# A change to a kernel

A Trainium2 kernel in raw Bass. Each change is traced through the code before it is run; then its result is given, and at the end why.

## The inputs

From the reference program:

~~~python
D_MODEL = 1024
BATCH = 1
SEQ = 1024
DEPTH = 1
CHUNK = 64
ATTN_HEAD_DIM = 64
ATTN_HEADS = (D_MODEL // 2) // ATTN_HEAD_DIM
ATTN_WIDTH = ATTN_HEADS * ATTN_HEAD_DIM
LEFT_CHUNKS = 8
BAND_CHUNKS = LEFT_CHUNKS + 1
REL_CLIP = 128
DN_HEAD_DIM = 128
DN_HEADS = (D_MODEL - ATTN_WIDTH) // DN_HEAD_DIM
DN_WIDTH = DN_HEADS * DN_HEAD_DIM
CONV_K = 4
FFN_HIDDEN = -(-8 * D_MODEL // (3 * 256)) * 256
IN_COLS = 3 * ATTN_WIDTH + 4 * DN_WIDTH + 2 * DN_HEADS
EPS = 1e-6
kernel_name = 'hymba_chunked_attn_gated_deltanet_block'
_drawn_inputs = setup_inputs
def setup_inputs(seed: int = 0) -> dict:
    key = jax.random.key(seed)
    ks = jax.random.split(key, 17)
    f32 = jnp.float32
    def nrm(k, shape, scale):
        return jax.random.normal(k, shape, f32) * scale
    def gain(k, n):
        return 1.0 + 0.01 * jax.random.normal(k, (DEPTH, n), f32)
    x = jax.random.normal(ks[0], (BATCH, SEQ, D_MODEL), f32)
    dt = jnp.exp(jax.random.uniform(ks[9], (DEPTH, DN_HEADS), f32, math.log(1e-3), math.log(1e-1)))
    return {
        'x': x,
        'norm_mix_g': gain(ks[1], D_MODEL),
        'w_in': nrm(ks[2], (DEPTH, D_MODEL, IN_COLS), D_MODEL ** -0.5),
        'attn_q_norm_g': gain(ks[3], ATTN_HEAD_DIM),
        'attn_k_norm_g': gain(ks[4], ATTN_HEAD_DIM),
        'rel_bias': nrm(ks[5], (DEPTH, 2 * REL_CLIP + 1, ATTN_HEADS), 0.1),
        'attn_out_norm_g': gain(ks[6], ATTN_WIDTH),
        'conv_w': nrm(ks[7], (DEPTH, CONV_K, 3 * DN_WIDTH), CONV_K ** -0.5),
        'a_log': jnp.log(jax.random.uniform(ks[8], (DEPTH, DN_HEADS), f32, 1.0, 16.0)),
        'dt_bias': dt + jnp.log(-jnp.expm1(-dt)),
        'dn_out_norm_g': gain(ks[10], DN_HEAD_DIM),
        'w_out': nrm(ks[11], (DEPTH, D_MODEL, D_MODEL), D_MODEL ** -0.5),
        'norm_ffn_g': gain(ks[12], D_MODEL),
        'w_gate': nrm(ks[13], (DEPTH, D_MODEL, FFN_HIDDEN), D_MODEL ** -0.5),
        'w_up': nrm(ks[14], (DEPTH, D_MODEL, FFN_HIDDEN), D_MODEL ** -0.5),
        'w_down': nrm(ks[15], (DEPTH, FFN_HIDDEN, D_MODEL), FFN_HIDDEN ** -0.5),
    }
def setup_inputs(seed=0):
    import zlib
    import numpy as np
    out = dict(_drawn_inputs(seed))
    spreads = {}
    factors = {'norm_mix_g': 4.31,
     'attn_q_norm_g': 7.999,
     'attn_k_norm_g': 8.0,
     'attn_out_norm_g': 64.0,
     'dn_out_norm_g': 31.357,
     'norm_ffn_g': 34.616,
     'rel_bias': 8.0}
    for name, (base, spread) in spreads.items():
        noise = np.random.default_rng([zlib.crc32(name.encode()), seed]).standard_normal(out[name].shape)
        drawn = base * np.exp(spread * noise) if base else spread * noise
        out[name] = __import__('jax').numpy.asarray(drawn.astype(out[name].dtype))
    for name, factor in factors.items():
        out[name] = (out[name] * factor).astype(out[name].dtype)
    return out
~~~

## The kernel

This version passes the check below. Parts that the changes do not touch are left out, as marked.

~~~python
from contextlib import ExitStack
import numpy as np
import concourse.bass as bass
from concourse import mybir
F32 = mybir.dt.float32
F32R = mybir.dt.float32r
ACT = mybir.ActivationFunctionType
ALU = mybir.AluOpType
ds = bass.ds
P = 128
T = 1024
D = 1024
NT = T // P
KT = D // P
HALF = 512
CHUNK = 64
DHA = 64
NHA = 8
# ... lines 19 to 26 left out
NF = FFN // P
# ... lines 28 to 31 left out
Q0, K0, V0, DQ0, DK0, DV0, Z0, NPROJ = 0, 4, 8, 12, 16, 20, 24, 28
U_GATES, U_TILE = 0, 1
U_OUT = U_TILE + NPROJ
N_UNITS = U_OUT + KT
# ... lines 36 to 39 left out
NPF = NF // 2
GATE, UP = 0, 1
ORDER = (1, 5, 7, 6, 2, 3, 4)
FIRST_PAIR = ((0, 1), (1, 1), (0, 2), (1, 2), (0, 5), (1, 5), (0, 7), (1, 7), (0, 6), (1, 6), (0, 3), (1, 3), (0, 4), (1, 4))
# ... lines 44 to 51 stand in the diff
DOWN_RAW_AT = {1: 0, 2: 2, 3: 3}
DOWN_ORDER = (1, 6, 2, 5, 7, 3, 4)
# ... lines 54 to 59 stand in the diff
             {"v_sum": 1, "u_sum": 2, "h11": 3, "c12": 4, "c22": 5, "h12": 6, "h22": 7, "c21": 8, "h21": 9,
              "sum_1": 10, "sum_3": 11, "sum_2": 12, "sum_4": 13})
# ... lines 62 to 64 left out
def dve_count(u, step, p):
    return len(DVE_STEPS[u]) * p + (DVE_STEPS if p else DVE_STEPS_0)[u][step]
S_DVE = {name: n + 1 for n, name in enumerate((
# ... lines 68 to 73 left out
def ge(eng, sem, value):
    if isinstance(value, int) and value <= 0:
        return
    eng.wait_ge(sem, value)
def at(t, per=1, plus=0):
    i, off = t
    return off * per + plus if i is None else i * (2 * per) + (off * per + plus)
def wait_apart(eng, sem, value, passed):
    if isinstance(value, int):
        ge(eng, sem, value)
    else:
# ... lines 85 to 91 stand in the diff
        def sem(name):
            return ctx.enter_context(nc.semaphore(name))
# ... lines 94 to 99 left out
        gq_col = sb("gq_col", [P, 1])
        gk_col = sb("gk_col", [P, 1])
# ... lines 102 to 117 left out
        def overlapped(*layouts):
            got = []
            for layout in layouts:
                with ExitStack() as stack:
                    got.append([sb(n, s, d, stack) for n, s, d in layout])
            return got
# ... lines 124 to 130 left out
        RAW, RAWG = raw_l[0], rawg_l[0]
        (split_l, hb_l) = overlapped([("SPLIT", [P, 2, 2, D], F32R)], [("HB", [P, 8, HALF], F32)])
        ctx.enter_context(nc.sbuf_tensor("region_split", [P, 4 * D], F32))
        SPLIT, HB = split_l[0], hb_l[0]
# ... lines 135 to 142 left out
        with ExitStack() as stack:
            HT = sb("HT", [P, 2, KT, T], F32R, stack)
# ... lines 145 to 151 stand in the diff
        DG, DB, KS, EX, DD, BR, PP, WT, VNEW, OSQ, ORS, STATE, NL, KB, VBD, IN, QD, KD, UT, TT = dna
# ... lines 153 to 165 stand in the diff
        PROJ = proj_l[0]
        LO, X2, HI, gain_ffn_bc, FXN, FJUNK = late_l
# ... lines 168 to 176 stand in the diff
        JUNK = PROJ[:, 16, :]
        EXT = PROJ[:, 15, :]
        ones, ones_pair = PROJ[:, 14, 0:P], PROJ[:, 14, P:2 * P]
# ... lines 180 to 182 left out
        ps = ctx.enter_context(nc.psum_tensor("ps", [P, 8, HALF], F32))
# ... lines 184 to 191 left out
        raw_in = [sem("raw_in0"), sem("raw_in1")]
        hi_done, split_done, unit_used = sem("hi_done"), sem("split_done"), sem("unit_used")
        nrm = {w: {n: sem(f"norm_{w}_{n}") for n in
# ... lines 195 to 199 left out
        def bank_pair(slot, base=0):
            b = base + 2 * slot
            return ps[:, b:b + 2, :]
        def unit_dma(sp, j, slot):
            sp.dma_start(RAW[:, slot, :], units[j, :, :] if isinstance(j, int)
                         else units[ds(j, 1), :, :].rearrange("u p n -> (u p) n")).then_inc(raw_in[slot], 16)
        def unit_split(pool, slot, turn, used, j, dst=None):
# ... lines 207 to 242 left out
        def columns_unit(pe, slot, bank, right, first=0, end=T):
# ... lines 244 to 254 left out
        def row_products(pe, bank, left, unit, first=True, last=True):
# ... lines 256 to 268 left out
        G = {n: sem("gate_" + n) for n in ("in", "act", "dve", "cum")}
        S = {n: sem("dn_" + n) for n in
             ("diag", "ks", "rows", "ex", "br", "exl", "sub", "pre", "dec", "qd", "gram", "in", "db", "nl", "turned",
              "kb", "kd", "vb", "u_masked", "u_first", "u_turned", "t_first", "wt_mm", "wt",
              "new_mm", "new", "out_mm", "kv_mm", "st", "osq", "osum", "oln", "ors", "of", "mixed")}
# ... lines 274 to 283 stand in the diff
            nt = min(qb + 1, BAND)
            return qb, s, nt, qb + 1 - nt
        def heads(bank):
# ... lines 287 to 299 left out
        def proj_banks(j):
            return PROJ[:, ds(j, 1), :].rearrange("p a (b c) -> p (a b) c", c=HALF)
        def out_bank(t):
            return 2 * t if t < 4 else 2 * (t % 2)
# ... lines 304 to 310 stand in the diff
                        ("s32", 0), ("add", 7), ("scale", 7)]
# ... lines 312 to 316 left out
        with nc.Block() as block:
            def down_load(sp, q):
                x, p = DOWN[q]
                i = DOWN_ORDER[x]
                s = q % RAWS
                if q >= RAWS:
# ... lines 323 to 336 stand in the diff
                    sp.dma_start(XIN[:, m, :], x[m * P:(m + 1) * P, :]).then_inc(x_in[m], 16)
                    if m == 1:
                        unit_dma(sp, 0, 0)
                    if m == 3:
                        unit_dma(sp, 1, 1)
                for half in range(2):
                    sp.dma_start(gq_col[half * 64:(half + 1) * 64, :], gain_q).then_inc(small_in, 16)
                    sp.dma_start(gk_col[half * 64:(half + 1) * 64, :], gain_k).then_inc(small_in, 16)
                sp.dma_start(gdn_col[:, :], gain_dn).then_inc(small_in, 16)
                sp.dma_start(gain_att_col[:, :], gain_att).then_inc(small_in, 16)
# ... lines 347 to 356 stand in the diff
                sp.wait_ge(S["qd"], NT)
# ... lines 358 to 360 left out
                for j in range(2 * ((U_OUT + 3) // 2), N_UNITS):
# ... lines 362 to 368 stand in the diff
                        F["kept_a" if t < 4 else "kept_b" if t < 6 else "raw_d_free"], 16)
# ... lines 370 to 394 stand in the diff
                        for t in range(NT):
                            sp.dma_start((XRA if t < 4 else XRB)[:, t % 4, :], kept[t * P:(t + 1) * P, :]).then_inc(R["x_in"], 16)
                    down_load(sp, q)
# ... lines 398 to 407 left out
            def dn_pool(pool, t):
# ... lines 409 to 427 left out
                pool.tensor_tensor(UT[:, p, :, :], NL[:, p, :, :], over_heads(level_mask[:, 0, :]),
                                   ALU.mult).then_inc(S["u_masked"], 1)
                pool.wait_ge(S["u_masked"], at(t, 1, 1))
                pool.tensor_tensor(UT[:, p, :, :], UT[:, p, :, :], over_heads(ident[:, :]),
                                   ALU.add).then_inc(S["u_first"], 1)
                wait_apart(pool, S["out_mm"], at(t, 1, 1), passed_pool)
# ... lines 434 to 461 stand in the diff
            def down_b(q, part):
                s = q % SLOTS
                return S324[:, s // 4, part, s % 4, :]
# ... lines 465 to 471 left out
            def _(pool):
# ... lines 473 to 525 left out
                for k in range(2, KT):
# ... lines 527 to 532 left out
                    if k == 4:
# ... lines 534 to 565 stand in the diff
                                       ALU.subtract).then_inc(R["b_lo"], 1)
# ... lines 567 to 658 left out
            def s1_act(act, m):
                act.wait_ge(F["s_dve"], S_DVE[f"s1_{m}"])
                act.activation(HI[:, 0:4, m * P:(m + 1) * P], X2[:, m - 4, HALF:T].rearrange("p (k c) -> p k c", c=P),
                               ACT.Copy).then_inc(F["s_act"], 1)
            def s_act(act, k, two):
                act.wait_ge(F["s_dve"], S_DVE[f"s{(3, 2, 4)[k]}_{two}"])
# ... lines 665 to 678 stand in the diff
                if i == 1:
                    act.wait_ge(F["prod"], n + 1)
                    if p:
                        act.wait_ge(B[u]["dve"], dve_count(u, "c21", p - 1))
                    act.activation((UV0, UV1)[u][:, 0, :], bank, ACT.Copy).then_inc(B[u]["act"], 1)
                if i == 5:
                    act.wait_ge(F["prod"], n + 1)
                    if p:
                        act.wait_ge(B[u]["dve"], dve_count(u, "c22", p - 1))
# ... lines 688 to 703 stand in the diff
                product_act(act, n)
            def down_act(act, q):
                x, p = DOWN[q]
                if q >= SLOTS:
# ... lines 708 to 714 stand in the diff
                act.activation(down_b(q, 0), RAB[:, q % RAWS, 1, :], ACT.Copy).then_inc(R["hi"], 1)
            def block_passed(eng, q):
                x, p = DOWN[q]
                if p == NPF - 1:
                    eng.wait_ge(R["done"], 4 * (x + 1))
# ... lines 720 to 726 left out
            def _(act):
# ... lines 728 to 772 left out
                def dn_qk_tile(t):
                    conv_tile(act, t, proj_tile(at(t)), lambda: side_scale(act, back(t, 1), back(t, 5), 1))
# ... lines 775 to 784 stand in the diff
                                   scale=taps[:, j - DQ0, CONV - 1:CONV]).then_inc(conv_first, 1)
                    if j == DV0:
                        side_scale(act, (None, DV0 - 1), (None, DV0 - 5), 1)
# ... lines 788 to 854 left out
                for step, m in FFN_NORM_ACT:
# ... lines 856 to 864 left out
                    else:
                        weight_cast(act, m)
# ... lines 867 to 885 stand in the diff
                down_act(act, 0)
                step_act(act, NPROD - 3)
# ... lines 888 to 912 left out
            def conv_taps(dve, t):
                dve.wait_ge(conv_first, at(t, 1, 1 - DQ0))
                for d in range(1, CONV):
                    y = PROJ[:, ds(at(t), 1), d:T].rearrange("p a c -> p (a c)")
                    if d > 1:
                        dve.wait_ge(conv_tap, at(t, 2, d - 1 - 2 * DQ0))
                    dve.scalar_tensor_tensor(
# ... lines 920 to 925 stand in the diff
                ge(dve, S["in"], at(t))
                dve.tensor_tensor(DD[:, :, :], heads(4), over_cols(tile_cols(gcum, at(t))),
                                  ALU.subtract).then_inc(S["sub"], 1)
# ... lines 929 to 1003 left out
            def part_dve(dve, m):
                dve.wait_ge(nrm["ffn"]["hi"], m + 1)
                bank = ps[:, 5 + 2 * (m % 2), :]
                dve.tensor_tensor(X2[:, m - 4, HALF:T], bank, X2[:, m - 4, 0:HALF], ALU.add).then_inc(F["s_dve"], 1)
# ... lines 1008 to 1021 left out
                dve.tensor_tensor(w, a_part(0, 0, two), w, ALU.subtract).then_inc(F["s_dve"], 1)
                dve.wait_ge(F["s_dve"], S_DVE[f"s3half_{two}"])
                dve.tensor_tensor(w, w, a_part(1, 0, two), ALU.add).then_inc(F["s_dve"], 1)
# ... lines 1025 to 1027 left out
                dve.tensor_tensor(w, w, a_part(0, 0, two), ALU.subtract).then_inc(F["s_dve"], 1)
                dve.wait_ge(F["s_dve"], S_DVE[f"s2half_{two}"])
                dve.tensor_tensor(w, w, a_part(1, 0, two), ALU.subtract).then_inc(F["s_dve"], 1)
# ... lines 1031 to 1033 left out
                dve.tensor_tensor(w, a_part(0, 4, two), w, ALU.subtract).then_inc(F["s_dve"], 1)
                dve.wait_ge(F["s_dve"], S_DVE[f"s4half_{two}"])
                dve.tensor_tensor(w, w, a_part(1, 4, two), ALU.add).then_inc(F["s_dve"], 1)
# ... lines 1037 to 1040 left out
            def product_dve(dve, n):
                p, u, i = PRODUCTS[n]
                bank = ps[:, 4 * u + BANK_AT[i], :]
                U, V = (UV0, UV1)[u][:, 0, :], (UV0, UV1)[u][:, 1, :]
                if i == 7:
                    dve.wait_ge(F["prod"], n + 1)
                    dve.wait_ge(B[u]["act"], act_count(u, "v", p))
                    dve.tensor_tensor(V, bank, V, ALU.add).then_inc(B[u]["dve"], 1)
                if i == 6:
                    dve.wait_ge(F["prod"], n + 1)
                    dve.wait_ge(B[u]["act"], act_count(u, "u", p))
                    dve.tensor_tensor(U, bank, U, ALU.add).then_inc(B[u]["dve"], 1)
# ... lines 1053 to 1093 stand in the diff
                dve.wait_ge(F["down_t"], 4 * p + 1)
                dve.tensor_tensor(RAWD[:, 1, :], RAWD[:, 3, :], RAWD[:, 1, :], ALU.subtract).then_inc(F["down_t"], 1)
                dve.wait_ge(F["down_t"], 4 * p + 2)
                dve.tensor_tensor(RAWD[:, 3, :], RAWD[:, 3, :], RAWD[:, 0, :], ALU.subtract).then_inc(F["down_t"], 1)
                dve.wait_ge(F["down_t"], 4 * p + 3)
                dve.tensor_tensor(RAWD[:, 2, :], RAWD[:, 2, :], RAWD[:, 3, :], ALU.subtract).then_inc(F["down_t"], 1)
# ... lines 1100 to 1120 left out
            def _(dve):
# ... lines 1122 to 1153 left out
                dve.scalar_tensor_tensor(out=gstep[:, :, :], in0=gstep[:, :, :], scalar=-1.0,
                                         in1=alog_row[:, :].unsqueeze(1).to_broadcast([P, NT, NHD]),
                                         op0=ALU.mult, op1=ALU.mult).then_inc(G["dve"], 1)
                dve.tensor_scalar(gq_col[:, :], gq_col[:, :], float(DHA) ** -0.5, None, ALU.mult).then_inc(J["q_gain"], 1)
                dve.wait_ge(J["q_gain"], 1)
                def attention_qk(t, gain):
# ... lines 1160 to 1173 stand in the diff
                                        ).then_inc(G["dve"], 1)
                conv_taps(dve, (None, DQ0))
# ... lines 1176 to 1182 left out
                dve.scalar_tensor_tensor(out=nbeg[:, :, :], in0=nbeg[:, :, :], scalar=-1.0, in1=beta[:, :, :],
                                         op0=ALU.mult, op1=ALU.mult).then_inc(G["dve"], 1)
                side_split(dve, (None, DQ0), (None, DQ0 - 4))
                def dn_qk(t, scale, split=True):
                    conv_taps(dve, t)
# ... lines 1188 to 1198 stand in the diff
                        conv_taps(dve, (None, j))
                        side_back(dve, j - 1)
                side_back(dve, DV0 + 3)
# ... lines 1202 to 1204 left out
                with dve.Fori(0, NPAIR // 2) as i:
                    dve.tensor_copy(KA[:, 0, :], proj_tile(i * 2 + K0)).then_inc(J["q"], 1)
                    dve.tensor_copy(QB[:, 0, :], proj_tile(i * 2 + Q0)).then_inc(J["q"], 1)
                    for u in range(2 * NU + 3):
# ... lines 1209 to 1215 left out
                        if u < 2 * NU:
                            slot = u // NU
# ... lines 1218 to 1448 left out
            def dn_pe(pe, t, before, after):
# ... lines 1450 to 1463 left out
                for lv in range(1, LEVELS):
# ... lines 1465 to 1482 left out
                    for c in range(2):
# ... lines 1484 to 1488 left out
                        for h in range(2):
                            if lv < LEVELS - 1:
                                bank, left, right = 2 * c + 1, UT[:, p, 2 * c + h, :], PP[:, 2 * c + h, :]
                            else:
                                bank, left, right = 2 * c, PP[:, 2 * c + h, :], UT[:, p, 2 * c + h, :]
# ... lines 1494 to 1510 left out
            def left_block(i, part, k):
                if i in (3, 6, 7):
                    return S324[:, {7: 0, 6: 1, 3: 2}[i], part, k, :]
                t, cols = (HI, LO)[part], slice(0, HALF) if i in (1, 2) else slice(HALF, T)
                return t[:, k + (4 if i in (2, 4) else 0), cols]
            def product_pe(pe, n):
                p, u, i = PRODUCTS[n]
                bank = 4 * u + BANK_AT[i]
# ... lines 1519 to 1539 left out
                if i == 4:
                    pe.wait_ge(B[u]["dve"], dve_count(u, "v_sum", p))
# ... lines 1542 to 1548 stand in the diff
            def down_pe(pe, q):
                x, p = DOWN[q]
                i = DOWN_ORDER[x]
                bank = 4 if i in (6, 5, 3) else 0
# ... lines 1553 to 1699 left out
def kernel(x, norm_mix_g, w_in, attn_q_norm_g, attn_k_norm_g, rel_bias, attn_out_norm_g, conv_w, a_log, dt_bias,
# ... lines 1701 to 1721 left out
    args = {n: nc.dram_tensor(n, a.shape, F32, kind="ExternalInput").ap() for n, a in arrays.items()}
    bias_ext = nc.dram_tensor("bias_ext", (NHA, 6 * P), F32, kind="Internal").ap()
# ... lines 1724 to 1732 stand in the diff
~~~

## The check

Each version is built for the chip and then run in the instruction-level simulator with its race detector on. The run must end, and the outputs must be finite and agree with the reference within bounds. A version can fail by a data race, a semaphore race, a deadlock, NaN or inf, wrong values, a read of memory that it has not written, or a refusal by the build. The simulator fills memory that was never written with NaN and refuses most reads of bytes that still belong to an earlier tile. The race detector takes semaphore waits and drains, with what follows from them, as order. Queue order serves between TensorE's matmuls and transposes, except in the row-tile case below; on another engine it does not order a compute instruction's write after an earlier compute instruction's read, whatever the distance. It also counts as data races, when nothing orders them, two engines on one PSUM bank and 32-partition quadrant, reads included; two matmuls from different row tiles of one tiling mode into one bank and quadrant; and two Pool instructions in which different Q7 cores both read or both write the same 16 partitions, the cores being counted from each operand's start partition. A wait on an engine's compute instruction covers its earlier compute instructions. Most reads of SBUF or PSUM bytes last written under another tensor's name are refused, padding included.

## Change 1, to the kernel above

~~~diff
--- before.py
+++ after.py
@@ -44,8 +44,22 @@
 PRODUCTS = [(0, u, i) for u, i in FIRST_PAIR] + [(p, u, i) for p in range(1, NPF) for u in (GATE, UP) for i in ORDER]
 PLACE = {key: n for n, key in enumerate(PRODUCTS)}
 NPROD = len(PRODUCTS)
-RING = 4
-RAW_AT = {1: 0, 5: 0, 6: 0, 2: 1, 4: 1, 7: 2, 3: 3}
+RING, BLOCKS = 7, 8
+RAW_AT = {1: 0, 2: 1, 3: 3}
+SUM_AT = {5: 0, 4: 1, 7: 2, 6: 3}
+QUADS = [(p, u) for p in range(NPF) for u in range(2)]
+QUAD_BUFS, QUAD_LAG, DOWN_LAG = 3, 4, 15
+QUADS_OF = {}
+for _j in range(16):
+    for _n in range(2 if _j % 2 and _j < 12 else 1):
+        QUADS_OF.setdefault(_j, []).append(sum(map(len, QUADS_OF.values())))
+NQUAD = len(QUADS)
+def quad_count(k):
+    return 16 * (k // QUAD_BUFS + 1)
+def quads_before(slot):
+    return len(range(slot, NQUAD, QUAD_BUFS)) if slot < QUAD_BUFS else 0
+def block_count(n):
+    return 16 * (quads_before(n % RAWS) + n // RAWS + 1)
 BANK_AT = {1: 0, 2: 0, 6: 1, 5: 2, 3: 2, 7: 3, 4: 3}
 HID_AT = {1: 0, 2: 1, 4: 2, 5: 3, 6: 4, 7: 5, 3: 6}
 DOWN_AT = {5: 0, 7: 1, 4: 2, 6: 3}
@@ -54,6 +68,8 @@
 DOWN = [(x, p) for x in range(len(DOWN_ORDER)) for p in range(NPF)]
 NDOWN = len(DOWN)
 SLOTS, RAWS = 8, 4
+def down_in_count(q):
+    return 16 * (quads_before(q % RAWS) + len(range(q % RAWS, NPROD, RAWS)) + 2 * (q // RAWS + 1))
 ACT_STEPS = ({"u": 1, "v": 2, "g11": 3, "g12": 4, "g22": 5, "g21": 6}, {"u": 1, "v": 2})
 ACT_STEPS_0 = ({"u": 1, "g11": 2, "v": 3, "g12": 4, "g22": 5, "g21": 6}, {"u": 1, "v": 2})
 DVE_STEPS = ({"v_sum": 1, "u_sum": 2, "c12": 3, "c22": 4, "c21": 5},
@@ -85,7 +101,7 @@
         eng.wait_ge(sem, value)
         eng.sem_inc(passed, 1)
 def hymba_block(nc, x, units, gain_mix, gain_q, gain_k, bias_rev, gain_att, conv_w, a_log, dt_bias,
-                gain_dn, gain_ffn, w_gate, w_up, w_down, bias_ext, bias_rows, kept, hidden, down_t, out):
+                gain_dn, gain_ffn, w_gate, w_up, w_down, bias_ext, bias_rows, kept, hidden, down_t, sums, out):
     with ExitStack() as ctx:
         def sb(name, shape, dt=F32, stack=ctx):
             return stack.enter_context(nc.sbuf_tensor(name, shape, dt))
@@ -145,7 +161,7 @@
         (att, dna, outs, ffn1, ffn2) = overlapped(
             att_layout, dn_layout,
             [("WO", [P, KT - 2, 2, D], F32R)],
-            [("S324", [P, 3, 2, 4, HALF], F32R), ("WR", [P, RING, 2, HALF], F32R)],
+            [("S324", [P, 3, 2, 4, HALF], F32R), ("WR", [P, 4, 2, HALF], F32R)],
             [("pad_s", [P, 2, 2, 4, HALF], F32), ("UVD", [P, 2, 4, HALF], F32)])
         ctx.enter_context(nc.sbuf_tensor("region1", [P, 2 * KT * T], F32))
         _, QB, KA, VB, BIAS, SX, PT = att
@@ -153,13 +169,15 @@
         WO = outs[0]
         S324, WR = ffn1
         UVD = ffn2[1]
-        (proj_l, late_l, mix_l, sq_l, uv_l, rawu_l, xr_l) = overlapped(
+        (proj_l, late_l, mix_l, sq_l, uv_l, wx_l, hb1_l, rawu_l, xr_l) = overlapped(
             [("PROJ", [P, NPROJ, T], F32)],
             [("LO", [P, KT, T], F32R), ("X2", [P, NT, T], F32), ("HI", [P, KT, T], F32R), ("gain_ffn_bc", [P, T], F32),
              ("FXN", [P, 2, T], F32), ("FJUNK", [P, T], F32)],
             [("MIX", [P, KT, T], F32)],
             [("pad_sq", [P, DV0 + 2, T], F32), ("SQS", [P, 2, T], F32R)],
             [("pad_uv", [P, 3 * KT + 1, T], F32), ("UV1", [P, 2, HALF], F32)],
+            [("pad_wx", [P, 3 * KT + 1, T], F32), ("WX", [P, RING - 4, 2, HALF], F32R)],
+            [("pad_hb", [P, KT, T], F32), ("HB1", [P, 8, HALF], F32)],
             [("pad_raw", [P, KT, T], F32), ("RAB", [P, RAWS, 2, HALF], F32), ("RAWU", [P, 4, HALF], F32),
              ("RAWD", [P, 4, HALF], F32)],
             [("pad_x", [P, 4, T], F32), ("XRA", [P, 4, T], F32), ("pad_y", [P, 12, T], F32), ("XRB", [P, 4, T], F32)])
@@ -168,9 +186,13 @@
         MIX = mix_l[0]
         SQS = sq_l[1]
         UV1 = uv_l[1]
+        WX, HB1 = wx_l[1], hb1_l[1]
         RAB, RAWU, RAWD = rawu_l[1:]
         XRA, XRB = xr_l[1], xr_l[3]
         ctx.enter_context(nc.sbuf_tensor("region2", [P, NPROJ * T], F32))
+        def quad(k):
+            b = 16 + 2 * (k % QUAD_BUFS)
+            return PROJ[:, b:b + 2, :].rearrange("p a (b c) -> p (a b) c", c=HALF)
         XIN = PROJ[:, 20:28, :]
         gain_mix_bc = PROJ[:, 19, :]
         XN = PROJ[:, 17:19, :]
@@ -274,10 +296,11 @@
         C = [{n: sem(f"dn_half{c}_{n}") for n in ("p_mm", "p", "t_mm", "t", "u_mm", "u")} for c in range(2)]
         mix_hi, mix_lo = sem("mix_hi"), sem("mix_lo")
         F = {n: sem("ffn_" + n) for n in
-             ("raw_d", "kept_a", "kept_b", "raw_d_free", "cast", "lo", "prod", "sum_g", "sum_u", "s_dve", "s_act", "h_out", "down_t")}
+             ("raw_d", "kept_a", "kept_b", "raw_d_free", "cast", "lo", "prod", "sums", "sums_out", "s_dve", "s_act", "down_t")}
+        h_out = [sem("ffn_h_out0"), sem("ffn_h_out1")]
         B = [{n: sem(f"ffn_{'gu'[u]}_{n}") for n in ("act", "dve")} for u in range(2)]
         R = {n: sem("down_" + n) for n in ("hi", "a_lo", "b_lo", "block", "done", "copied", "x", "x_in")}
-        ab_in = [sem(f"down_raw_in{i}") for i in range(RAWS)]
+        block_in = [sem(f"block_in{i}") for i in range(RAWS)]
         NU = 2 * NT
         def unit_of(w):
             qb, s = TILE_ORDER[w // 2], w % 2
@@ -304,7 +327,7 @@
         HTP = (HT[:, 0, :, :], HT[:, 1, :, :])
         FFN_NORM_ACT = [("stats", 0), ("stats", 1), ("stats", 2), ("stats", 3), ("hi", 0), ("hi", 1), ("stats", 4),
                         ("hi", 2), ("hi", 3), ("stats", 5), ("part", 4), ("cast", 0), ("part", 5), ("stats", 6), ("s1", 4),
-                        ("s1", 5), ("cast", 1), ("cast", 2), ("stats", 7)]
+                        ("s1", 5), ("cast", 1), ("cast", 2), ("cast", 3), ("stats", 7)]
         FFN_NORM_DVE = [("add", 0), ("add", 1), ("add", 2), ("add", 3), ("scale", 0), ("scale", 1), ("add", 4),
                         ("lo", 0), ("scale", 2), ("lo", 1), ("scale", 3), ("add", 5), ("lo", 2), ("scale", 4),
                         ("lo", 3), ("scale", 5), ("add", 6), ("part", 4), ("scale", 6), ("part", 5), ("s1", 4), ("s1", 5),
@@ -323,14 +346,40 @@
                     sp.wait_ge(R["a_lo"], q - RAWS + 1)
                     sp.wait_ge(R["b_lo"], q - RAWS + 1)
                 else:
-                    sp.wait_ge(F["s_dve"], S_DVE["s4lo_1"])
-                sp.wait_ge(F["h_out"], 16 * (p + 1))
-                sp.dma_start(RAB[:, s, 0, :], hidden[p, :, HID_AT[i], :]).then_inc(ab_in[s], 16)
+                    sp.wait_ge(F["cast"], NPROD)
+                    sp.wait_ge(h_out[1], 16 * (NPF // 2))
+                sp.wait_ge(h_out[p % 2], 16 * (p // 2 + 1))
+                sp.dma_start(RAB[:, s, 0, :], hidden[p, :, HID_AT[i], :]).then_inc(block_in[s], 16)
                 if i in DOWN_AT:
                     sp.wait_ge(F["raw_d_free"], 32 + 16 * (p + 1))
-                    sp.dma_start(RAB[:, s, 1, :], down_t[p, :, DOWN_AT[i], :]).then_inc(ab_in[s], 16)
+                    sp.dma_start(RAB[:, s, 1, :], down_t[p, :, DOWN_AT[i], :]).then_inc(block_in[s], 16)
                 else:
-                    sp.dma_start(RAB[:, s, 1, :], w_down[p, :, DOWN_RAW_AT[i], :]).then_inc(ab_in[s], 16)
+                    sp.dma_start(RAB[:, s, 1, :], w_down[p, :, DOWN_RAW_AT[i], :]).then_inc(block_in[s], 16)
+            def quad_load(sp, k):
+                p, u = QUADS[k]
+                sp.dma_start(quad(k), (w_gate, w_up)[u][p]).then_inc(block_in[k % QUAD_BUFS], 16)
+            def quad_store(sp, k):
+                p, u = QUADS[k]
+                sp.wait_ge(F["sums"], 3 * (k + 1))
+                sp.dma_start(sums[p, u], quad(k)).then_inc(F["sums_out"], 16)
+                if k + QUAD_BUFS < NQUAD:
+                    sp.wait_ge(F["sums_out"], 16 * (k + 1))
+                    quad_load(sp, k + QUAD_BUFS)
+            def block_load(sp, n):
+                p, u, i = PRODUCTS[n]
+                if n >= BLOCKS:
+                    sp.wait_ge(F["lo"], n - BLOCKS + 1)
+                if n >= RAWS:
+                    sp.wait_ge(F["cast"], n - RAWS + 1)
+                src = (w_gate, w_up)[u][p, :, RAW_AT[i], :] if i in RAW_AT else sums[p, u, :, SUM_AT[i], :]
+                sp.dma_start(raw_block(n), src).then_inc(block_in[n % RAWS], 16)
+            def raw_block(n):
+                return (RAWG, RAWU)[n % BLOCKS // 4][:, n % 4, :]
+            def weights(n):
+                s = n % RING
+                return WR[:, s, :, :] if s < 4 else WX[:, s - 4, :, :]
+            def hid(p):
+                return (HB, HB1)[p % 2]
             @block.sync
             def _(sp):
                 for m in range(NT):
@@ -347,10 +396,15 @@
                 sp.dma_start(taps[:, :, :], conv_w).then_inc(small_in, 16)
                 sp.dma_start(alog_row[:, :], a_log.partition_broadcast(P)).then_inc(small_in, 16)
                 sp.dma_start(dtb_row[:, :], dt_bias.partition_broadcast(P)).then_inc(small_in, 16)
-                with sp.Fori(1, (U_OUT + 3) // 2) as i:
-                    for slot in range(2):
-                        sp.wait_ge(split_done, i * 2 + (slot - 1))
-                        unit_dma(sp, i * 2 + slot, slot)
+                for j in range(2, 2 * ((U_OUT + 3) // 2)):
+                    sp.wait_ge(split_done, j - 1)
+                    unit_dma(sp, j, j % 2)
+                    if j == 3:
+                        sp.wait_ge(nrm["inp"]["turned"], NT)
+                        for k in range(QUAD_BUFS):
+                            quad_load(sp, k)
+                    for k in QUADS_OF.get(j - QUAD_LAG, ()):
+                        quad_store(sp, k)
                 sp.wait_ge(A["mix"], 4)
                 for m in range(4):
                     sp.dma_start(X2[:, m, :], x[m * P:(m + 1) * P, :]).then_inc(x_in[m], 16)
@@ -362,7 +416,9 @@
                     sp.wait_ge(split_done, j - 1)
                     unit_dma(sp, j, j % 2)
                 sp.wait_ge(split_done, N_UNITS)
-                sp.dma_start(RAWG[:, :, :], w_gate[0]).then_inc(raw_in[GATE], 16)
+                sp.wait_ge(F["sums_out"], 16 * NQUAD)
+                for n in range(4):
+                    block_load(sp, n)
                 for t in range(NT):
                     sp.wait_ge(rows_added, t + 1)
                     sp.dma_start(kept[t * P:(t + 1) * P, :], X2[:, t, :]).then_inc(
@@ -370,25 +426,25 @@
                     if t == 6:
                         sp.wait_ge(nrm["ffn"]["xn"], 6)
                         sp.wait_ge(F["kept_b"], 32)
-                        sp.dma_start(RAWU[:, :, :], w_up[0]).then_inc(raw_in[UP], 16)
-                for p in range(NPF):
-                    if p == 0:
-                        sp.wait_ge(nrm["ffn"]["xn"], NT)
-                    sp.wait_ge(F["raw_d_free"], 32 + 16 * p)
-                    sp.dma_start(RAWD[:, :, :], w_down[p]).then_inc(F["raw_d"], 16)
-                    if p + 1 < NPF:
-                        sp.wait_ge(F["lo"], PLACE[p, GATE, 4] + 1)
-                        sp.dma_start(RAWG[:, :, :], w_gate[p + 1]).then_inc(raw_in[GATE], 16)
-                    sp.wait_ge(F["down_t"], 4 * (p + 1))
-                    sp.dma_start(down_t[p], RAWD[:, :, :]).then_inc(F["raw_d_free"], 16)
-                    if p + 1 < NPF:
-                        sp.wait_ge(F["lo"], PLACE[p, UP, 4] + 1)
-                        sp.dma_start(RAWU[:, :, :], w_up[p + 1]).then_inc(raw_in[UP], 16)
-                    else:
-                        for q in range(SLOTS):
-                            down_load(sp, q)
-                    sp.wait_ge(B[UP]["dve"], dve_count(UP, "sum_4", p))
-                    sp.dma_start(hidden[p], HB[:, 0:7, :]).then_inc(F["h_out"], 16)
+                        for n in range(4, BLOCKS):
+                            block_load(sp, n)
+                sp.wait_ge(nrm["ffn"]["xn"], NT)
+                for n in range(BLOCKS, NPROD + DOWN_LAG):
+                    if n < NPROD:
+                        block_load(sp, n)
+                    for p in range(NPF):
+                        if n == PLACE[p, GATE, 2] + DOWN_LAG - 10:
+                            sp.wait_ge(F["raw_d_free"], 32 + 16 * p)
+                            sp.dma_start(RAWD[:, :, :], w_down[p]).then_inc(F["raw_d"], 16)
+                        if n == PLACE[p, GATE, 2] + DOWN_LAG:
+                            sp.wait_ge(F["down_t"], 4 * (p + 1))
+                            sp.dma_start(down_t[p], RAWD[:, :, :]).then_inc(F["raw_d_free"], 16)
+                        if n == PLACE[p, UP, 4] + DOWN_LAG:
+                            if p == NPF - 1:
+                                for q in range(SLOTS):
+                                    down_load(sp, q)
+                            sp.wait_ge(B[UP]["dve"], dve_count(UP, "sum_4", p))
+                            sp.dma_start(hidden[p], hid(p)[:, 0:7, :]).then_inc(h_out[p % 2], 16)
                 for q in range(SLOTS, NDOWN):
                     if q == 16:
                         sp.wait_ge(F["prod"], NPROD)
@@ -434,28 +490,10 @@
                 wait_apart(pool, S["ex"], at(t, 1, 1), passed_pool)
                 pool.tensor_tensor(QD[:, p, :, :], PROJ[:, DQ0:DQ0 + NHD, tokens(t)], EX[:, :, :],
                                    ALU.mult).then_inc(S["qd"], 1)
-            def raw_block(u, k):
-                return (RAWG, RAWU)[u][:, k, :]
-            def weight_lo(pool, p, u, i):
-                n = PLACE[p, u, i]
+            def weight_lo(pool, n):
                 pool.wait_ge(F["cast"], n + 1)
-                pool.tensor_tensor(WR[:, n % RING, 1, :], raw_block(u, RAW_AT[i]), WR[:, n % RING, 0, :].bitcast(F32),
+                pool.tensor_tensor(weights(n)[:, 1, :], raw_block(n), weights(n)[:, 0, :].bitcast(F32),
                                    ALU.subtract).then_inc(F["lo"], 1)
-            def weight_sum_1(pool, p, u):
-                done = F["sum_u" if u else "sum_g"]
-                pool.wait_ge(F["lo"], PLACE[p, u, 1] + 1)
-                pool.tensor_tensor(raw_block(u, 0), raw_block(u, 2), raw_block(u, 0), ALU.subtract).then_inc(done, 1)
-                pool.wait_ge(done, 4 * p + 1)
-                pool.tensor_tensor(raw_block(u, 2), raw_block(u, 3), raw_block(u, 2), ALU.subtract).then_inc(done, 1)
-            def weight_sum_2(pool, p, u):
-                done = F["sum_u" if u else "sum_g"]
-                pool.wait_ge(F["lo"], PLACE[p, u, 5] + 1)
-                pool.tensor_tensor(raw_block(u, 0), raw_block(u, 3), raw_block(u, 0), ALU.subtract).then_inc(done, 1)
-            def weight_sum_3(pool, p, u):
-                done = F["sum_u" if u else "sum_g"]
-                pool.wait_ge(F["lo"], PLACE[p, u, 2] + 1)
-                pool.wait_ge(done, 4 * p + 3)
-                pool.tensor_tensor(raw_block(u, 1), raw_block(u, 1), raw_block(u, 0), ALU.subtract).then_inc(done, 1)
             def down_a(q, part):
                 s = q % SLOTS
                 return (HI, LO)[part][:, s % 4, (s // 4) * HALF:(s // 4 + 1) * HALF]
@@ -534,32 +572,8 @@
                         pool.wait_ge(S["mixed"], NT + FREE0)
                     j = U_OUT + k
                     unit_split(pool, j % 2, j // 2 + 1, 0, j + 1, WO[:, k - 2, :, :])
-                weight_lo(pool, 0, GATE, 1)
-                weight_sum_1(pool, 0, GATE)
-                weight_lo(pool, 0, UP, 1)
-                weight_sum_1(pool, 0, UP)
-                weight_lo(pool, 0, GATE, 2)
-                weight_lo(pool, 0, UP, 2)
-                weight_lo(pool, 0, GATE, 5)
-                weight_sum_2(pool, 0, GATE)
-                weight_lo(pool, 0, UP, 5)
-                weight_sum_2(pool, 0, UP)
-                weight_sum_3(pool, 0, GATE)
-                weight_sum_3(pool, 0, UP)
-                for i in (7, 6, 3, 4):
-                    weight_lo(pool, 0, GATE, i)
-                    weight_lo(pool, 0, UP, i)
-                for p in range(1, NPF):
-                    for u in (GATE, UP):
-                        weight_lo(pool, p, u, 1)
-                        weight_sum_1(pool, p, u)
-                        weight_lo(pool, p, u, 5)
-                        weight_sum_2(pool, p, u)
-                        for i in (7, 6, 2):
-                            weight_lo(pool, p, u, i)
-                        weight_sum_3(pool, p, u)
-                        for i in (3, 4):
-                            weight_lo(pool, p, u, i)
+                for n in range(NPROD):
+                    weight_lo(pool, n)
                 for q in range(NDOWN):
                     pool.wait_ge(R["hi"], 2 * q + 2)
                     pool.tensor_tensor(down_b(q, 1), RAB[:, q % RAWS, 1, :], down_b(q, 0).bitcast(F32),
@@ -665,14 +679,12 @@
                 act.wait_ge(unit_used, N_UNITS)
                 act.activation(s_part(k, 0, two), s_whole(k, two), ACT.Copy).then_inc(F["s_act"], 1)
             def weight_cast(act, n):
-                p, u, i = PRODUCTS[n]
                 if n >= RING:
                     act.wait_ge(F["prod"], n - RING + 1)
-                if i == 1:
-                    act.wait_ge(raw_in[u], 16 * ((N_UNITS + 1 - u) // 2 + p + 1))
-                if i in (5, 7, 6, 4):
-                    act.wait_ge(F["sum_u" if u else "sum_g"], 4 * p + (5, 7, 6, 4).index(i) + 1)
-                act.activation(WR[:, n % RING, 0, :], raw_block(u, RAW_AT[i]), ACT.Copy).then_inc(F["cast"], 1)
+                elif n >= 4:
+                    act.wait_ge(nrm["ffn"]["turned"], NT)
+                act.wait_ge(block_in[n % RAWS], block_count(n))
+                act.activation(weights(n)[:, 0, :], raw_block(n), ACT.Copy).then_inc(F["cast"], 1)
             def product_act(act, n):
                 p, u, i = PRODUCTS[n]
                 bank = ps[:, 4 * u + BANK_AT[i], :]
@@ -688,16 +700,16 @@
                     act.activation((UV0, UV1)[u][:, 1, :], bank, ACT.Copy).then_inc(B[u]["act"], 1)
                 if i == 2 and u == GATE:
                     act.wait_ge(F["prod"], n + 1)
-                    ge(act, F["h_out"], 16 * p)
-                    act.activation(HB[:, 0, :], bank, ACT.Silu).then_inc(B[GATE]["act"], 1)
+                    ge(act, h_out[p % 2], 16 * (p // 2))
+                    act.activation(hid(p)[:, 0, :], bank, ACT.Silu).then_inc(B[GATE]["act"], 1)
                 if i == 3 and u == GATE:
                     act.wait_ge(B[GATE]["dve"], dve_count(GATE, "c12", p))
-                    act.activation(HB[:, 1, :], HB[:, 1, :], ACT.Silu).then_inc(B[GATE]["act"], 1)
+                    act.activation(hid(p)[:, 1, :], hid(p)[:, 1, :], ACT.Silu).then_inc(B[GATE]["act"], 1)
                     act.wait_ge(B[GATE]["dve"], dve_count(GATE, "c22", p))
-                    act.activation(HB[:, 2, :], HB[:, 2, :], ACT.Silu).then_inc(B[GATE]["act"], 1)
+                    act.activation(hid(p)[:, 2, :], hid(p)[:, 2, :], ACT.Silu).then_inc(B[GATE]["act"], 1)
                 if i == 4 and u == GATE:
                     act.wait_ge(B[GATE]["dve"], dve_count(GATE, "c21", p))
-                    act.activation(HB[:, 7, :], HB[:, 7, :], ACT.Silu).then_inc(B[GATE]["act"], 1)
+                    act.activation(hid(p)[:, 7, :], hid(p)[:, 7, :], ACT.Silu).then_inc(B[GATE]["act"], 1)
             def step_act(act, n):
                 if n + RING - 1 < NPROD:
                     weight_cast(act, n + RING - 1)
@@ -708,7 +720,7 @@
                     block_passed(act, q - SLOTS)
                 else:
                     act.wait_ge(F["prod"], PLACE[NPF - 1, UP, (1 if q < 4 else 5)] + 1)
-                act.wait_ge(ab_in[q % RAWS], 32 * (q // RAWS + 1))
+                act.wait_ge(block_in[q % RAWS], down_in_count(q))
                 act.activation(down_a(q, 0), RAB[:, q % RAWS, 0, :], ACT.Copy).then_inc(R["hi"], 1)
                 if q < SLOTS:
                     act.wait_ge(F["prod"], PLACE[NPF - 1, UP, (7 if q < 4 else 6)] + 1)
@@ -775,10 +787,10 @@
                     conv_square(act, t)
                 conv_tile(act, (None, DQ0), proj_tile(DQ0))
                 conv_square(act, (None, DQ0))
-                with act.Fori(DQ0 // 2, DQ0 // 2 + 3) as i:
-                    for off in (1, 2):
-                        dn_qk_tile((i, off))
-                dn_qk_tile((None, DV0 - 1))
+                for j in range(DQ0 + 1, DV0):
+                    if j == DK0:
+                        act.wait_ge(F["sums_out"], 16 * NQUAD)
+                    dn_qk_tile((None, j))
                 for j in range(DV0, DV0 + 4):
                     act.wait_ge(unit_used, U_TILE + j + 1)
                     act.activation(proj_banks(j), bank_pair(slot_of((None, j)), 4), ACT.Copy,
@@ -867,19 +879,27 @@
                 s_act(act, 0, 0)
                 s_act(act, 1, 0)
                 part_act(act, 6)
-                step_act(act, 0)
+                product_act(act, 0)
                 s1_act(act, 6)
-                step_act(act, 1)
-                step_act(act, 2)
+                product_act(act, 1)
+                product_act(act, 2)
                 part_act(act, 7)
                 s1_act(act, 7)
-                step_act(act, 3)
+                weight_cast(act, 4)
+                weight_cast(act, 5)
+                product_act(act, 3)
                 s_act(act, 0, 1)
-                step_act(act, 4)
+                weight_cast(act, 6)
+                product_act(act, 4)
                 s_act(act, 1, 1)
-                step_act(act, 5)
+                weight_cast(act, 7)
+                product_act(act, 5)
                 s_act(act, 2, 0)
                 s_act(act, 2, 1)
+                weight_cast(act, 8)
+                weight_cast(act, 9)
+                weight_cast(act, 10)
+                weight_cast(act, 11)
                 for n in range(6, NPROD - 4):
                     step_act(act, n)
                 step_act(act, NPROD - 4)
@@ -920,6 +940,15 @@
                         out=y, in0=bank_pair(slot_of(t), 4).rearrange("p b c -> p (b c)")[:, 0:T - d],
                         scalar=taps[:, ds(at(t, 1, -DQ0), 1), CONV - 1 - d], in1=y,
                         op0=ALU.mult, op1=ALU.add).then_inc(conv_tap if d < CONV - 1 else banks_free, 1)
+            def weight_sums(dve, j):
+                for k in QUADS_OF.get(j, ()):
+                    b = quad(k)
+                    dve.wait_ge(block_in[k % QUAD_BUFS], quad_count(k))
+                    dve.tensor_tensor(b[:, 0:3:2, :], b[:, 2:4, :], b[:, 0:3:2, :], ALU.subtract).then_inc(F["sums"], 1)
+                    dve.wait_ge(F["sums"], 3 * k + 1)
+                    dve.tensor_tensor(b[:, 3, :], b[:, 3, :], b[:, 0, :], ALU.subtract).then_inc(F["sums"], 1)
+                    dve.wait_ge(F["sums"], 3 * k + 2)
+                    dve.tensor_tensor(b[:, 1, :], b[:, 1, :], b[:, 3, :], ALU.subtract).then_inc(F["sums"], 1)
             def dn_dve_sub(dve, t):
                 dve.wait_ge(S["ex"], at(t, 1, 1))
                 ge(dve, S["kd"], at(t, 4))
@@ -1053,41 +1082,41 @@
                 if i == 2 and u == UP:
                     dve.wait_ge(F["prod"], n + 1)
                     dve.wait_ge(B[GATE]["act"], act_count(GATE, "g11", p))
-                    dve.tensor_tensor(HB[:, 0, :], bank, HB[:, 0, :], ALU.mult).then_inc(B[UP]["dve"], 1)
+                    dve.tensor_tensor(hid(p)[:, 0, :], bank, hid(p)[:, 0, :], ALU.mult).then_inc(B[UP]["dve"], 1)
                 if i == 3:
                     dve.wait_ge(F["prod"], n + 1)
                     dve.wait_ge(B[u]["dve"], dve_count(u, "u_sum", p))
                     if u == GATE:
-                        ge(dve, F["h_out"], 16 * p)
-                    dve.tensor_tensor(HB[:, 3 if u else 1, :], bank, U, ALU.add).then_inc(B[u]["dve"], 1)
+                        ge(dve, h_out[p % 2], 16 * (p // 2))
+                    dve.tensor_tensor(hid(p)[:, 3 if u else 1, :], bank, U, ALU.add).then_inc(B[u]["dve"], 1)
                     dve.wait_ge(B[u]["dve"], dve_count(u, "v_sum", p))
-                    dve.tensor_tensor(HB[:, 4 if u else 2, :], V, U, ALU.add).then_inc(B[u]["dve"], 1)
+                    dve.tensor_tensor(hid(p)[:, 4 if u else 2, :], V, U, ALU.add).then_inc(B[u]["dve"], 1)
                     if u == UP:
                         dve.wait_ge(B[GATE]["act"], act_count(GATE, "g12", p))
                         dve.wait_ge(B[UP]["dve"], dve_count(UP, "c12", p))
-                        dve.tensor_tensor(HB[:, 1, :], HB[:, 3, :], HB[:, 1, :], ALU.mult).then_inc(B[UP]["dve"], 1)
+                        dve.tensor_tensor(hid(p)[:, 1, :], hid(p)[:, 3, :], hid(p)[:, 1, :], ALU.mult).then_inc(B[UP]["dve"], 1)
                         dve.wait_ge(B[GATE]["act"], act_count(GATE, "g22", p))
                         dve.wait_ge(B[UP]["dve"], dve_count(UP, "c22", p))
-                        dve.tensor_tensor(HB[:, 2, :], HB[:, 4, :], HB[:, 2, :], ALU.mult).then_inc(B[UP]["dve"], 1)
+                        dve.tensor_tensor(hid(p)[:, 2, :], hid(p)[:, 4, :], hid(p)[:, 2, :], ALU.mult).then_inc(B[UP]["dve"], 1)
                 if i == 4:
                     dve.wait_ge(F["prod"], n + 1)
-                    dve.tensor_tensor(HB[:, 5 if u else 7, :], bank, U, ALU.add).then_inc(B[u]["dve"], 1)
+                    dve.tensor_tensor(hid(p)[:, 5 if u else 7, :], bank, U, ALU.add).then_inc(B[u]["dve"], 1)
                     if u == UP:
                         dve.wait_ge(B[GATE]["act"], act_count(GATE, "g21", p))
                         dve.wait_ge(B[UP]["dve"], dve_count(UP, "c21", p))
-                        dve.tensor_tensor(HB[:, 7, :], HB[:, 5, :], HB[:, 7, :], ALU.mult).then_inc(B[UP]["dve"], 1)
+                        dve.tensor_tensor(hid(p)[:, 7, :], hid(p)[:, 5, :], hid(p)[:, 7, :], ALU.mult).then_inc(B[UP]["dve"], 1)
                         hidden_sums(dve, p)
             def hidden_sums(dve, p):
                 dve.wait_ge(B[UP]["dve"], dve_count(UP, "h21", p))
                 dve.wait_ge(B[UP]["dve"], dve_count(UP, "h22", p))
-                dve.tensor_tensor(HB[:, 3, :], HB[:, 7, :], HB[:, 2, :], ALU.add).then_inc(B[UP]["dve"], 1)
+                dve.tensor_tensor(hid(p)[:, 3, :], hid(p)[:, 7, :], hid(p)[:, 2, :], ALU.add).then_inc(B[UP]["dve"], 1)
                 dve.wait_ge(B[UP]["dve"], dve_count(UP, "h11", p))
-                dve.tensor_tensor(HB[:, 5, :], HB[:, 0, :], HB[:, 7, :], ALU.subtract).then_inc(B[UP]["dve"], 1)
+                dve.tensor_tensor(hid(p)[:, 5, :], hid(p)[:, 0, :], hid(p)[:, 7, :], ALU.subtract).then_inc(B[UP]["dve"], 1)
                 dve.wait_ge(B[UP]["dve"], dve_count(UP, "sum_1", p))
-                dve.tensor_tensor(HB[:, 4, :], HB[:, 3, :], HB[:, 0, :], ALU.subtract).then_inc(B[UP]["dve"], 1)
+                dve.tensor_tensor(hid(p)[:, 4, :], hid(p)[:, 3, :], hid(p)[:, 0, :], ALU.subtract).then_inc(B[UP]["dve"], 1)
                 dve.wait_ge(B[UP]["dve"], dve_count(UP, "h12", p))
                 dve.wait_ge(B[UP]["dve"], dve_count(UP, "sum_2", p))
-                dve.tensor_tensor(HB[:, 6, :], HB[:, 1, :], HB[:, 4, :], ALU.subtract).then_inc(B[UP]["dve"], 1)
+                dve.tensor_tensor(hid(p)[:, 6, :], hid(p)[:, 1, :], hid(p)[:, 4, :], ALU.subtract).then_inc(B[UP]["dve"], 1)
             def down_sums(dve, p):
                 dve.wait_ge(F["raw_d"], 16 * (p + 1))
                 dve.tensor_tensor(RAWD[:, 0, :], RAWD[:, 1, :], RAWD[:, 0, :], ALU.subtract).then_inc(F["down_t"], 1)
@@ -1160,14 +1189,14 @@
                     side_split(dve, t, t)
                     side_norm(dve, back(t, 1), back(t, 1), gain[:, 0:1])
                 side_split(dve, (None, 0), (None, 0))
-                with dve.Fori(0, 2) as i:
-                    for off in (1, 2):
-                        attention_qk((i, off), gq_col)
-                for j in range(K0 + 1, V0):
-                    attention_qk((None, j), gk_col)
+                weight_sums(dve, 0)
+                for j in range(Q0 + 1, V0):
+                    attention_qk((None, j), gq_col if j <= K0 else gk_col)
+                    weight_sums(dve, j)
                 side_norm(dve, (None, V0 - 1), (None, V0 - 1), gk_col[:, 0:1])
                 for j in range(V0, V0 + 4):
                     side_back(dve, j)
+                    weight_sums(dve, j)
                     if j == V0:
                         dve.wait_ge(G["cum"], 1)
                         dve.tensor_copy(gcum[:, :, :], ps[:, 3, 0:NT * NHD].rearrange("p (m c) -> p m c", c=NHD)
@@ -1188,11 +1217,10 @@
                     side_norm(dve, back(t, 1), back(t, 5), scale)
                     if split:
                         side_split(dve, t, back(t, 4))
-                with dve.Fori(DQ0 // 2, DQ0 // 2 + 2) as i:
-                    for off in (1, 2):
-                        dn_qk((i, off), float(P) ** -0.5)
-                for j in range(DK0 + 1, DV0):
-                    dn_qk((None, j), 1.0)
+                weight_sums(dve, DQ0)
+                for j in range(DQ0 + 1, DV0):
+                    dn_qk((None, j), float(P) ** -0.5 if j <= DK0 else 1.0)
+                    weight_sums(dve, j)
                 dn_qk((None, DV0), 1.0, False)
                 for j in range(DV0, DV0 + 4):
                     if j > DV0:
@@ -1542,7 +1570,7 @@
                 for k in range(4):
                     for part in range(2):
                         for other in range(2 - part):
-                            mm = pe.matmul(ps[:, bank, :], WR[:, n % RING, part, k * P:(k + 1) * P], left_block(i, other, k),
+                            mm = pe.matmul(ps[:, bank, :], weights(n)[:, part, k * P:(k + 1) * P], left_block(i, other, k),
                                            start=(i in (1, 5, 6, 7) and k == 0 and part == 0 and other == 0),
                                            stop=(k == 3 and part == 1), skip_group_check=i in (2, 3, 4))
                 mm.then_inc(F["prod"], 1)
@@ -1724,9 +1752,10 @@
     bias_rows = nc.dram_tensor("bias_rows", (NPAIR, 2, P, KEYS), F32, kind="Internal").ap()
     kept = nc.dram_tensor("kept", (T, D), F32, kind="Internal").ap()
     hidden = nc.dram_tensor("hidden", (NPF, P, 7, HALF), F32, kind="Internal").ap()
+    sums = nc.dram_tensor("sums", (NPF, 2, P, 4, HALF), F32, kind="Internal").ap()
     down_t = nc.dram_tensor("down_t", (NPF, P, 4, HALF), F32, kind="Internal").ap()
     out = nc.dram_tensor("out", (T, D), F32, kind="ExternalOutput").ap()
-    hymba_block(nc, bias_ext=bias_ext, bias_rows=bias_rows, kept=kept, hidden=hidden, down_t=down_t,
+    hymba_block(nc, bias_ext=bias_ext, bias_rows=bias_rows, kept=kept, hidden=hidden, down_t=down_t, sums=sums,
                 out=out, **args)
     r = run_bass_kernel_spmd(nc, [arrays], core_ids=[0])
     return r.results[0]["out"].reshape(1, T, D)
~~~

### Trace

1. The hunks in order.
- Constants: RING 4→7, BLOCKS 8, SUM_AT, QUADS, QUADS_OF, QUAD_LAG 4, DOWN_LAG 15, count helpers.
- DRAM `sums`.
- WR fixed at 4 slots; WX and HB1 added in region2; `quad(k)` views PROJ tiles 16 to 21.
- Semaphores: `sums`, `sums_out`, `h_out` pair, `block_in` for quads, blocks and down loads.
- FFN_NORM_ACT gains ("cast", 3).
- SP: quad loads and stores, per-block loads, RAWD and hidden traffic moved into one loop over n.
- Pool: weight sums removed, `weight_lo(n)` in order.
- Act: casts wait on `block_in`, HB becomes `hid(p)`, the cast schedule changes, a loop is unrolled.
- DVE: `weight_sums` added, `hid(p)`, loops unrolled.
- PE: `weights(n)`. Kernel: the `sums` tensor.

2. Quad counts. FFN is 2816, NF 22, NPF 11, NQUAD 22. QUADS_OF gives 16 entries plus one more for each of j = 1, 3, 5, 7, 9, 11, which is 22. Quads k and k+3 share a buffer and `block_in[k % 3]`. `quad_load(sp, k + QUAD_BUFS)` follows `sp.wait_ge(F["sums_out"], 16 * (k + 1))`, which follows DVE's three sums and so DVE's wait for load k. One load is in flight per semaphore. Stores 19 to 21 overlap, but their readers wait for the full 352. Counting closes.

3. Quad placement. Tiles 16 to 21 were XN, gain_mix_bc and part of XIN. Loads 0 to 2 follow `nrm["inp"]["turned"]` at NT, the end of the turn. Projection j lands in PROJ tile j. Act waits `F["sums_out"], 16 * NQUAD` at j == DK0 = 16, before it fills tile 16, provided earlier stores do not need that tile. SP's last store comes at j−4 = 15, loading unit 19. That load needs split 18, while tile 16 is unit 17, and SP's store needs only `weight_sums(dve, 15)`. `weight_sums(15)` follows `dn_qk(15)`, whose `conv_taps` need projection 15. Whether `split_done` 18 can arrive while Act holds at 16 depends on `unit_split`'s body, which is left out. `split_done, j - 1` is 18 for j = 19, so splits of units 0 to 17 suffice, and unit 17 is the one holding projection 16. Nothing printed makes that split wait for Act's evacuation of projection 16. No cycle is shown.

4. DVE sums. In `b[:, 0:3:2, :] = b[:, 2:4, :] - b[:, 0:3:2, :]`, output blocks 0 and 2 come from inputs 2, 3 and 0, 2. The results are b2−b0 and b3−b2. An aliasing question arises: output block 2 overwrites input block 2, which the first half reads earlier. The Trainium skill's VectorE page gives two-tensor ops no two-port mode, so the halves go in ascending order. Then b3 becomes b3−(b2−b0), and b1 becomes b1 minus that. SUM_AT {5: 0, 4: 1, 7: 2, 6: 3} matches the removed sums: 7 is b3−b2, 5 is b2−b0, 6 is b3−b0', 4 is b1−b0''. This closes.

5. Block loads. Block n reuses raw slot n % 8 after `F["lo"], n - BLOCKS + 1`. It reuses semaphore n % 4 after `F["cast"], n - RAWS + 1`, and that cast waited for load n−4. For n = 0, `block_count` is 16*(8+0+1) = 144, and slot 0 carried 8 quads. For n = 3 it is 16. This closes. At t == 6, blocks 4 to 7 need casts 0 to 3, and `("cast", 3)` stands before `("stats", 7)`, so SP can reach t = 7.

6. Down loads. `down_in_count(0)` is 16*(8 + blocks of slot 0 + 2), with the two RAB DMAs last. HB1 and RAB both occupy region2 tiles 8 to 11. `h_out[1], 16 * (NPF // 2)` = 80 covers odd p = 1, 3, 5, 7, 9. This closes.

7. Does WX share bytes with live data? pad_wx is 3*KT+1 = 25 tiles, and so is pad_uv. WX covers tiles 25 to 27 and UV1 covers tile 25, so WX[:, 0] is exactly UV1. Cast 4 overwrites UV1[:, 0] after `product_act(act, 1)` wrote U there. DVE at n = 9 (UP, 6) reads U, bytes last written under WX. `lo(11)` also writes UV1[:, 1] with only cast 11 behind it, which needs prod ≥ 5, while DVE's V sum at n = 7 needs prod ≥ 8; nothing printed orders those two. This is a fault once DVE reaches products 7 to 9.

8. Does every RAWD load still get issued? The new guard is `if n == PLACE[p, GATE, 2] + DOWN_LAG - 10:` within `for n in range(BLOCKS, NPROD + DOWN_LAG)`. FIRST_PAIR begins (0,1), (1,1), (0,2), so PLACE[0, GATE, 2] = 2 and the guard asks for n = 2 + 15 − 10 = 7. The loop starts at 8. For p = 0 the load never runs. For p = 1, PLACE is 14 + 4 = 18, so it fires at n = 23. The removed loop issued w_down[0] at its first trip; no other printed line issues it.

9. Consequence. At n = 2 + 15 = 17 SP executes `sp.wait_ge(F["down_t"], 4 * (p + 1))`, i.e. 4. `down_t` is raised only by `down_sums`, whose first line is `dve.wait_ge(F["raw_d"], 16 * (p + 1))`, i.e. 16 for p = 0. `raw_d` would first rise at SP's n = 23, behind n = 17. SP and DVE wait on each other on every schedule.

10. Which is met first? The call site of `down_sums(dve, 0)` is left out. The new lags anchor both the RAWD load and the `down_t` store to product (p, GATE, 2), as the hidden store is anchored to (p, UP, 4), its producer. That points to the call standing near product 2. DVE then stops before products 7 and 9, and the UV1 accesses of step 7 on DVE never occur. The remaining touches of UV1 and WX are by Act, Pool and PE: `product_act(5)` waits prod ≥ 6, past product 4's read, and `lo(11)` follows cast 11, which follows `product_act(5)` on Act. If the call stands later than product 9, the race or the refused read comes first.

11. Weighing. The missing w_down[0] load is a certain deadlock, and probably the first fault met, because DVE waits for it near product 2. The WX/UV1 overlap is a second real fault, a race or a read of WX bytes as UV1, if DVE gets that far. The forecast is a hang.

Verdict before the run: it deadlocks (chance of passing: 2 in 100).

### Result

The version failed with a data race.

~~~text
RaceCondition: Single-core race (core 0)
WRITE(WX) without proper synchronization with prior op WRITE(UV1) which is DVE instruction #922, but this WRITE is only synchronized with DVE instructions through #921.
Prior Instruction I-5736 : DVE TensorTensor wait:S[ffn_u_act]>=2 out=[dt.float32@UV1_set+512:[[1024, 128], [1, 512]]] in=[dt.float32@ps_set+3584:[[4096, 128], [1, 512]], dt.float32@UV1_set+512:[[1024, 128], [1, 512]]] op=AluOpType.add  update:S[ffn_u_dve]++1
Current Instruction I-1545 :  PL TensorTensor wait:S[ffn_cast]>=12 out=[dt.float32r@WX_set+512:[[3072, 128], [1, 512]]] in=[dt.float32@RAWG_set+1536:[[2048, 128], [1, 512]], dt.float32@WX_set:[[3072, 128], [1, 512]]] op=AluOpType.subtract  update:S[ffn_lo]++1
~~~

## Trying a fix

Step 7 found this fault: I-5736 is DVE's V sum at n = 7 writing UV1[:, 1], and I-1545 is Pool's lo(11), behind ffn_cast 12, writing those bytes through WX[:, 0]. UV1 must leave WX's tiles; step 8's skipped RAWD load at n = 7 is also mended.

~~~diff
--- before.py
+++ after.py
@@ -176,5 +176,5 @@
             [("MIX", [P, KT, T], F32)],
             [("pad_sq", [P, DV0 + 2, T], F32), ("SQS", [P, 2, T], F32R)],
-            [("pad_uv", [P, 3 * KT + 1, T], F32), ("UV1", [P, 2, HALF], F32)],
+            [("pad_uv", [P, 3 * KT, T], F32), ("UV1", [P, 2, HALF], F32)],
             [("pad_wx", [P, 3 * KT + 1, T], F32), ("WX", [P, RING - 4, 2, HALF], F32R)],
             [("pad_hb", [P, KT, T], F32), ("HB1", [P, 8, HALF], F32)],
@@ -430,6 +430,6 @@
                             block_load(sp, n)
                 sp.wait_ge(nrm["ffn"]["xn"], NT)
-                for n in range(BLOCKS, NPROD + DOWN_LAG):
-                    if n < NPROD:
+                for n in range(BLOCKS - 1, NPROD + DOWN_LAG):
+                    if BLOCKS <= n < NPROD:
                         block_load(sp, n)
                     for p in range(NPF):
~~~

UV1 moves to tile 24, the old gain_ffn_bc, and WX keeps tiles 25 to 27. The last gain read is likely DVE's scale 7; s1_act(6) waits for the later s1_6 before product_act(1) writes UV1. The loop now reaches n = 7 and issues w_down[0] before block 8, as the old order did. The main risks are a left-out use of tile 24 and a later race over HB1, RAB or the block counts. A pass is more likely than not. Chance of passing: 67 in 100.

The patched version passed the check.

The pass bears out moving UV1 to tile 24, clear of WX in tiles 25 to 27; the patched version was not run on a chip. This cures the overlap by layout, adds no wait and keeps seven ring slots. The loop hunk, which issues the p = 0 RAWD load at n = 7 and adds no block load, was not tested alone. That `s1_6` follows the last gain read on DVE is a guess at left-out lines.

## Why change 1 failed

The rule is the check's: semaphore waits and drains, with what follows from them, order two engines' accesses to shared bytes. Before the change the four ring slots all lay in WR, in region1, so `weight_cast` and `weight_lo` never touched UV1 in region2.

A chip would be harmed. `weight_cast(act, 4)` stands after `product_act(act, 1)` on Act and overwrites U before DVE's (UP, 6) sum reads it, and V is exposed to the race.

The skipped load breaks another rule: a wait needs its count raised by an instruction that does not stand behind it, directly or through another engine's wait. Before the change SP issued `w_down[0]` on the first trip of its loop over p, ahead of the wait for `down_t`.

The trace in hindsight. Step 7 found the reported pair exactly; the ranking in steps 10 and 11 was wrong. Step 10 says "That points to the call standing near product 2", an inference from store lags in place of the left-out call site. The message counts the product 7 sum as a prior operation, so DVE likely got past that point.

The printed order also showed that block 11 is loaded at n = 11, before SP blocks at n = 17. Pool's conflicting write therefore needed nothing from SP's n = 17. It did need DVE's s4 steps, since cast 11 stands after `s_act(act, 2, 1)`, so only DVE's position was open.

The missing `w_down[0]` load of steps 8 and 9 is sound by count: 2 + 15 − 10 = 7, while the loop starts at 8. No run shows the hang, since the race came first.

The other recounted numbers hold: 22 quads, 144 and 16, 80. Step 3's list of what tiles 16 to 21 held leaves out `JUNK`, which is tile 16; this has no part in the failure.

To carry over. When a ring is enlarged into a region of overlapped layouts, list the tile range of each layout live at that time. A found overlap should not be ranked behind a hang whose position on the racing engine rests on an unprinted call site.
